# A change to a kernel

A Trainium2 kernel in raw Bass. Each change is traced through the code before it is run; then its result is given, and at the end why.

## The inputs

From the reference program:

~~~python
D_MODEL = 1024
BATCH = 1
SEQ = 256
DEPTH = 2
N_EVEN = (DEPTH + 1) // 2
N_ODD = DEPTH // 2
MLSTM_HEADS = 4
MLSTM_HEAD_DIM = 128
MLSTM_W = MLSTM_HEADS * MLSTM_HEAD_DIM
MLSTM_CHUNK = 128
CONV_K = 4
NSA_HEADS = 8
NSA_GROUPS = 2
NSA_HPG = NSA_HEADS // NSA_GROUPS
NSA_HEAD_DIM = 64
NSA_W = NSA_HEADS * NSA_HEAD_DIM
NSA_KV_W = NSA_GROUPS * NSA_HEAD_DIM
CMP_LEN = 32
CMP_STRIDE = 16
CMP_HIDDEN = 128
SEL_BLOCK = 64
SEL_TOPK = 16
WINDOW = 512
Q_BLOCK = 128
ROPE_THETA = 500000.0
ROPE_DIM = NSA_HEAD_DIM // 4
EVEN_MIX_W = MLSTM_W + NSA_W
MLSTM_SPLITS = (MLSTM_W,) * 5 + (MLSTM_HEADS, MLSTM_HEADS)
NSA_SPLITS = (NSA_W,) + (NSA_KV_W,) * 6 + (3 * NSA_HEADS, NSA_W)
MLSTM_COLS = sum(MLSTM_SPLITS)
NSA_COLS = sum(NSA_SPLITS)
EVEN_IN_COLS = MLSTM_COLS + NSA_COLS
HGRN_HEADS = 8
HGRN_HEAD_DIM = 128
HGRN_W = HGRN_HEADS * HGRN_HEAD_DIM
HGRN_CHUNK = 64
ODD_IN_COLS = 4 * HGRN_W
EPS = 1e-6
NEG = -1e30
DEPTH_2 = 1
N_META = 16
BLOCK = 128
HEAD_DIM = 64
D_FF = 2816
def setup_inputs(seed=0):
    out = dict(first_inputs(seed))
    for name, value in second_inputs(seed + 1).items():
        if name != "x":
            out[name + "_2"] = value
    return out
def setup_inputs(seed=0):
    import zlib
    import numpy as np
    out = dict(_drawn_inputs(seed))
    spreads = {}
    factors = {'mlstm_conv_b': 8.0,
     'mlstm_head_norm': 8.0,
     'nsa_q_norm': 8.0,
     'nsa_k_norm': 8.0,
     'cmp_k_pos': 8.0,
     'cmp_v_pos': 3.322,
     'hgrn_head_norm': 4.989,
     'ffn1_norm_2': 7.26,
     'mix_norm_2': 4.452,
     'rwkv_w_up_2': 4.806,
     'rwkv_k_k_2': 200.0,
     'rwkv_k_a_2': 3.846,
     'rwkv_lnx_w_2': 195.586,
     'rwkv_lnx_b_2': 194.794,
     'ffn2_norm_2': 27.916,
     'final_norm_2': 22.902}
    for name, (base, spread) in spreads.items():
        noise = np.random.default_rng([zlib.crc32(name.encode()), seed]).standard_normal(out[name].shape)
        drawn = base * np.exp(spread * noise) if base else spread * noise
        out[name] = __import__('jax').numpy.asarray(drawn.astype(out[name].dtype))
    for name, factor in factors.items():
        out[name] = (out[name] * factor).astype(out[name].dtype)
    return out
~~~

## The kernel

This version passes the check below. Parts that the changes do not touch are left out, as marked.

~~~python
from contextlib import ExitStack
import numpy as np
import concourse.bass as bass
from concourse import mybir
F32 = mybir.dt.float32
F32R = mybir.dt.float32r
BF16 = mybir.dt.bfloat16
U32 = mybir.dt.uint32
ALU = mybir.AluOpType
ACT = mybir.ActivationFunctionType
AX = mybir.AxisListType
P = 128
D = 1024
KT = D // P
T = 256
TM = 16
TT = T + TM
# ... lines 18 to 23 left out
SLOTS = 4
# ... lines 25 to 32 left out
H_UNITS = 32
# ... lines 34 to 38 left out
U_C = U_E + C_AFTER
U_EO = U_E + E_UNITS + C_UNITS
U_H = U_EO + KT
U_HO = U_H + H_UNITS
U_F1 = U_HO + KT
U_P = U_F1 + GU_UNITS + DN_UNITS
U_PO = U_P + P_UNITS
# ... lines 46 to 51 left out
ATT_AT = {j: p for p, j in enumerate((18, 19, 20, 21, 22, 23, 25, 27, 28))}
CMP_AT = {19: 0, 21: 1}
ML_AT = {j: m for m, j in enumerate(range(29, 34))}
EO_HALVES = ((4, 5, 6, 7), (0, 1, 2, 3))
PO_HALVES = ((0, 1, 2, 3), (4, 5, 6, 7))
# ... lines 57 to 63 stand in the diff
V_LOWS = tuple(V_LOW_AT.values())
P_RWKV = [12, 13, 4, 5, 6, 7, 0, 1, 2, 3] + [None] * 12 + [8, 9, 10, 11]
P_STICK = [None] * 10 + [(n, j) for j in range(4) for n in "qkv"] + [None] * 4
P_OWNER = "".join("a" if t is None else "v" for t in P_RWKV)
P_Z = {12: 0, 15: 1, 18: 2, 21: 3}
P_VT = {13: 0, 16: 1, 19: 2, 22: 3}
G_E = 0
G_EO = G_E + E_UNITS
G_H = G_EO + KT
G_HO = G_H + H_UNITS
G_F1 = G_HO + KT
G_P = G_F1 + GU_UNITS + KT
# ... lines 76 to 79 left out
MM_BANKS = 4
def chunk_bank(c):
    return (2, 3, 6, 7)[c]
def drained(owner, g):
    return OWNER[:g + 1].count(owner)
# ... lines 85 to 87 left out
    at, out = 0, {}
# ... lines 89 to 106 left out
def constants():
# ... lines 108 to 119 left out
    def rope(pos):
        half = 8
# ... lines 122 to 181 left out
    at = [0]
# ... lines 183 to 206 left out
    for half in EO_HALVES:
# ... lines 208 to 227 left out
    for half in PO_HALVES:
# ... lines 229 to 274 left out
    x_t = f["x"][0].T.reshape(KT, P, T).transpose(1, 0, 2)
    meta_t = f["meta_tokens_2"].T.reshape(KT, P, TM).transpose(1, 0, 2)
    x_in = np.concatenate([meta_t, x_t], 2)
    return {"stream": stream, "vec": vec, "row": row, "mat": mat, "cst": constants(),
            "x": np.ascontiguousarray(x_in, np.float32)}
ONCE = {
    "TensorE": (
        "small_t", "bcum", "gate_rows", "dup_done", "nqk_ss", "nqk_rot", "hx_t", "w2_done", "kc_ss", "kc_rot",
        "cmp_s", "mh_ss", "hg_o", "hg_o2", "hg_ss", "hg_ss2", "lora_w", "lora_a", "kk_ss", "bonus", "g_out"),
    "ScalarE": (
        "lb_e", "log1p", "nqk_sq", "hx_sq", "hx_th", "hx_f", "kc_sq", "kc_rs", "gates_th", "nz_th", "cmp_e", "qk_th",
        "mh_sq", "mh_rs", "hg_sq", "hg_sq2", "hg_rs", "hg_rs2",
        "lora_th", "g_th", "decay_th", "a_th", "kk_sq", "kk_rs", "e_c", "e_cx", "e_nc", ),
    "VectorE": (
        "lb_arg", "logf", "hx_arg", "gelu_ready", "kc_n", "kc_ready", "cmp_sub", "cmp_p",
        "kk_raw", "kk_n2", "cum", "cum_x", "bonus_in", "g_in", "bonus_out"),
}
def groups_at(b):
    return (0, 1, 2) if b < TM else (0, 1)
def level_count(li, g):
# ... lines 295 to 297 left out
NORMS = ("norm0", "norm1", "ffn1", "mix", "ffn2", "final")
LATE = ("ffn1", "ffn2")
TINY = 2e-38
SUMMED = {"norm0": 7, "norm1": 5, "ffn1": 7, "mix": 5, "ffn2": 7, "final": 5}
def sums_up_to(tag):
    return sum(SUMMED[n] - 1 for n in NORMS[:NORMS.index(tag) + 1])
def used_by(g):
    if G_E <= g < G_E + E_UNITS:
        return even_unit(g - G_E) + 1
    for g0, u0 in ((G_EO, U_EO), (G_PO, U_PO)):
        if g0 <= g < g0 + KT:
            return u0 + 4 + (g - g0) // 2 + 1
    for g0, u0, n in ((G_H, U_H, H_UNITS), (G_HO, U_HO, KT),
                      (G_F1, U_F1, GU_UNITS), (G_P, U_P, P_UNITS), (G_F2, U_F2, GU_UNITS)):
        if g0 <= g < g0 + n:
            return u0 + (g - g0) + 1
    g0, u0 = (G_F1, U_F1) if g < G_P else (G_F2, U_F2)
    m = g - g0 - GU_UNITS
    return u0 + GU_UNITS + (FT * (m + 1) - 1) // KT + 1
def program(nc, stream, vec_d, row_d, mat_d, cst_d, x_d, out_d):
    with ExitStack() as ctx:
# ... lines 319 to 321 left out
        def S(name):
            for engine, names in ONCE.items():
                if name in names:
                    name = engine + "_once"
            if name not in sems:
                sems[name] = ctx.enter_context(nc.semaphore(name))
            return sems[name]
        def once(name):
            for names in ONCE.values():
                if name in names:
                    return S(name), names.index(name) + 1
# ... lines 333 to 335 left out
        aH = sb("aH", [P, KT, TT], F32R)
        aL = sb("aL", [P, KT, TT], F32R)
# ... lines 338 to 341 left out
        mixT = sb("mixT", [P, KT, TT], at=own)
        own.close()
        fxH = sb("fxH", [P, KT, TT], F32R)
        fxL = sb("fxL", [P, KT, TT], F32R)
# ... lines 346 to 349 left out
        eps = sb("eps", [P, 6])
# ... lines 351 to 355 left out
        ps = ctx.enter_context(nc.psum_tensor("ps", [P, 8, 512], F32))
# ... lines 357 to 405 left out
        fQ = sb("fQ", [P, 8, T], at=hg)
        fZ = mixT[:, :, TM:TT]
# ... lines 408 to 410 left out
        dif = sb("dif", [P, 2, 8 * T], at=hg)
# ... lines 412 to 459 left out
        tailV = tail[:, 256:320]
        mx.close()
        def late_tile(m):
            return ps[:, 4 + m % 2, 0:T]
# ... lines 464 to 470 stand in the diff
            at = CST[name]
            return cst[0:rows, at:at + n] if at < CST1 else cst1[0:rows, at - CST1:at - CST1 + n]
        def mid(ap, n):
            return ap.unsqueeze(1).broadcast_to([ap.shape[0], n, ap.shape[-1]])
        def end(ap, n):
            return ap.unsqueeze(2).broadcast_to([ap.shape[0], ap.shape[1], n])
        def in_order(eng, own):
            n = {}
            def step(ins, sem=own):
                key = next((e for e, names in ONCE.items() if sem in names), sem)
                n[key] = n.get(key, 0) + 1
                assert key == sem or once(sem)[1] == n[key], sem
                ins.then_inc(S(sem), 1)
                eng.wait_ge(S(sem), n[key])
# ... lines 485 to 487 left out
        def _(sp):
# ... lines 489 to 506 left out
            for k in range(0, KT, 2):
                sp.wait_ge(S("norm_h"), (len(NORMS) - 1) * KT + k + 2)
# ... lines 509 to 511 left out
        def _(pool):
            def low(s, u):
                pool.wait_ge(S("w_high"), u + 1)
                nc.gpsimd.tensor_tensor(wlo[:, s, :], ring[:, s, :], whi[:, s, :].bitcast(F32),
                                        ALU.subtract).then_inc(S("w_split"), 1)
# ... lines 517 to 526 left out
            def decays(lev):
# ... lines 528 to 535 left out
                nc.gpsimd.tensor_tensor(d[:, :, :, b:], cv[:, :, :, b:], ends, ALU.subtract).then_inc(S("lev_d"), 1)
# ... lines 537 to 554 left out
            for j in range(20, H_UNITS):
                if j in DECAYS_AT:
                    decays(DECAYS_AT[j])
                if j in V_LOWS:
                    pool.wait_ge(S("w_split"), U_H + j)
# ... lines 560 to 569 left out
        def _(pe):
            def mm(out, lhsT, rhs, start=True, stop=True):
                return nc.tensor.matmul(out, lhsT, rhs, start=start, stop=stop, skip_group_check=True)
            def mm3(out, l_high, l_low, r_high, r_low, start, stop):
                mm(out, l_high, r_high, start, False)
                mm(out, l_high, r_low, False, False)
                return mm(out, l_low, r_high, False, stop)
            def weights(u):
                pe.wait_ge(S("w_split"), u + 1)
                return [w[:, u % SLOTS, :].rearrange("p (k n) -> p k n", n=P) for w in (whi, wlo)]
            def bank(g):
                if g >= MM_BANKS:
# ... lines 582 to 592 stand in the diff
                xh, xl = acts(tag)
                parts = [weights(u + j) + [bank(g + j)] for j in range(2)]
                for k in range(KT):
                    pe.wait_ge(S(ready[0]), ready[1] + k + 1)
                    for wh, wl, b in parts:
                        m = mm3(ps[:, b, 0:TT - t0], wh[:, k, :], wl[:, k, :], xh[:, k, t0:TT], xl[:, k, t0:TT],
                                k == 0, k == KT - 1)
                        if k == KT - 1:
                            m.then_inc(S("w_used"), 1)
            def token_pair(u, g, ready):
# ... lines 603 to 605 left out
                wh, wl = [w[:, u % SLOTS:u % SLOTS + 2, :] for w in (whi, wlo)]
                for tt in range(2):
                    for k in range(KT):
                        pe.wait_ge(S(ready[0]), ready[1] + k + 1)
# ... lines 610 to 612 left out
                m.then_inc(S("w_used"), 2)
# ... lines 614 to 630 left out
            def even_in():
                ready = ("norm_h", 0)
# ... lines 633 to 677 left out
            def doubled():
                pe.wait_ge(S("drained_a"), drained("a", G_E + E_KC + 1))
# ... lines 680 to 683 left out
            def compress():
                pe.wait_ge(S("xc_ready"), 10)
                for kind in range(2):
                    for half in range(2):
                        wh, wl = weights(U_C + 2 * kind + half)
# ... lines 689 to 692 left out
                        m.then_inc(S("w_used"), 1)
            def small_columns():
                pe.wait_ge(S("consts_in"), 64)
                pe.wait_ge(S("drained_a"), drained("a", G_E + E_SMALL))
# ... lines 697 to 718 left out
            def forget_sums():
# ... lines 720 to 722 left out
                mm(ps[:, 4, 4:8], C("ones"), gl[:, 3, 0:4], False, True).then_inc(S("bcum"), 1)
# ... lines 724 to 745 left out
            def mlstm_back(h):
                pe.wait_ge(S("mlstm_st"), h + 1)
                if h == 0:
                    pe.wait_ge(S("att_o"), 8)
                    pe.wait_ge(S("drained_v"), drained("v", G_E + E_V + 3))
# ... lines 751 to 758 left out
            def head_squares():
                pe.wait_ge(*once("mh_sq"))
                for h in range(4):
                    m = mm(ps[:, 4 + h, 0:T], C("ones"), rs[:, h, :])
                m.then_inc(S("mh_ss"), 1)
            def compressed_scores():
# ... lines 765 to 771 left out
                m.then_inc(S("cmp_s"), 1)
# ... lines 773 to 812 left out
            def outputs(p):
# ... lines 814 to 820 left out
                for turn in range(qt + 1):
                    t = p if p < 4 else 4 + 2 * (p - 4) + turn
                    pe.wait_ge(S("att_pt"), t + 1)
                    for n, (kind, st, g) in enumerate(blocks(p, turn)):
                        m = mm(ps[64 * g:64 * g + 64, 7, 0:P], vsw[:, kind, st, 64 * g:64 * g + 64], pt[:, t % 2, n * P:(n + 1) * P],
# ... lines 826 to 834 stand in the diff
                        wh, wl = weights(U_EO + 4 * h + m)
                        b = bank(G_EO + m) if h == 0 else (G_EO + m) % MM_BANKS
                        for i in range(2):
                            for n, k in enumerate(half):
                                pe.wait_ge(S("mix_split"), 4 * h + n + 1)
                                last = mm3(ps[:, b, i * T:(i + 1) * T], wh[:, 4 * i + n, :], wl[:, 4 * i + n, :],
                                           fxH[:, k, TM:TT], fxL[:, k, TM:TT], h == 0 and i == 0 and n == 0, h == 1 and n == 3)
                            if h == 0 and m == 1 and i == 0:
                                head_squares()
                        last.then_inc(S("w_used"), 1)
# ... lines 845 to 851 stand in the diff
                        feature_tile(U_H + j, G_H + j, TM, ready)
                    if j in LEVEL_AT:
                        level(LEVEL_AT[j])
            def level(lev):
                q = qkl[:, lev % 2, :].rearrange("p (h t w) -> p h t w", h=8, t=2)
                pe.wait_ge(S("lev_qk"), lev + 1)
                if lev < 8:
                    for j in range(16):
                        h, tt = j // 2, j % 2
                        key = q[:, h, tt, :] if lev else fK[:, h, tt * P:(tt + 1) * P]
                        query = q[:, h, tt, :] if lev else fQ[:, h, tt * P:(tt + 1) * P]
                        if lev and j % 4 == 0:
                            pe.wait_ge(S("lev_a"), 4 * (lev - 1) + j // 4 + 1)
                        m = mm(ps[:, 4 + j // 4, (j % 4) * P:(j % 4 + 1) * P], key, query)
                        if j % 4 == 3:
                            m.then_inc(S("lev_s"), 1)
                else:
                    for h in range(8):
                        if h % 4 == 0:
                            pe.wait_ge(S("lev_a"), 4 * 7 + h // 4 + 1)
                        m = mm(ps[:, 4 + h // 4, (h % 4) * P:(h % 4 + 1) * P], q[:, h, 0, :], q[:, h, 1, :])
# ... lines 873 to 880 stand in the diff
                    mm(o[:, P:T], v0, hX[:, h, :], True, False)
                    m = mm(o[:, P:T], v1, hA[:, h, 1, :], False, True)
# ... lines 883 to 896 stand in the diff
                def gate_up(it, f4):
                    for j in range(2 * f4, 2 * f4 + 2):
                        pe.wait_ge(S("w_split"), it * 8 + (u0 + j + 1))
                        pe.wait_ge(S("drained_v"), it * 8 + (d0 + j - 3))
                        s = (u0 + j) % SLOTS
                        for k in range(KT):
                            at = slice(k * P, (k + 1) * P)
                            m = mm3(ps[:, (g0 + j) % MM_BANKS, 0:TT - c0], whi[:, s, at], wlo[:, s, at], xh[:, k, c0:TT], xl[:, k, c0:TT],
                                    k == 0, k == KT - 1)
                        m.then_inc(S("w_used"), 1)
                if tag == "ffn1":
                    pe.wait_ge(S("meta_lo"), KT)
                feature_pair(u0, g0, c0, ("norm_h", NORMS.index(tag) * KT), tag)
                norm(tag, TT - c0)
# ... lines 911 to 917 left out
                for m in range(KT):
                    b = bank(g0 + GU_UNITS + m)
                    for k in range(FT):
                        n = m * FT + k
                        u = u0 + GU_UNITS + n // KT
                        if n % KT == 0:
                            wh, wl = weights(u)
                        if m == 0:
                            pe.wait_ge(S("drained_v"), d0 + 2 * k + 2)
                        last = mm3(ps[:, b, 0:TT - c0], wh[:, n % KT, :], wl[:, n % KT, :], fH[:, k, c0:TT], fL[:, k, c0:TT],
                                   k == 0, k == FT - 1)
                        if n % KT == KT - 1:
                            last.then_inc(S("w_used"), 1)
            def mixed(h, m):
                wh, wl = weights(U_PO + 4 * h + m)
                b = (G_PO + m) % MM_BANKS
                for i in range(2):
                    for n, k in enumerate(PO_HALVES[h]):
                        pe.wait_ge(S("mix_split"), 2 * KT + 4 * h + n + 1)
                        last = mm3(ps[:, b, i * T:(i + 1) * T], wh[:, 4 * i + n, :], wl[:, 4 * i + n, :],
                                   aH[:, k, TM:TT], aL[:, k, TM:TT], h == 0 and i == 0 and n == 0, h == 1 and n == 3)
                last.then_inc(S("w_used"), 1)
# ... lines 940 to 943 left out
                    feature_tile(U_P + j, G_P + j, 0, ("norm_h", 3 * KT))
# ... lines 945 to 954 left out
            def decay_rates():
# ... lines 956 to 958 left out
                m.then_inc(S("lora_w"), 1)
            def learning_rates():
# ... lines 961 to 963 left out
                m.then_inc(S("lora_a"), 1)
            def key_lengths():
# ... lines 966 to 969 left out
                m.then_inc(S("kk_ss"), 1)
            def stick_logits(m):
                pe.wait_ge(S("drained_a"), drained("a", G_P + 11 + 3 * m))
# ... lines 973 to 981 left out
                for lo, hi in ((0, 128), (272, 400), (416, 432)):
                    for e in range(2):
                        last = mm(ps[:, 4 + e, lo:hi], ident_bf[:], notyet_bf[:, 0:hi - lo], False, False)
                last.then_inc(S("sb_z"), 1)
            def stick_values(j, g):
                pe.wait_ge(S("drained_a"), drained("a", g))
# ... lines 988 to 992 left out
            def stick_sums(m):
                pe.wait_ge(S("sb_sp"), m + 1)
                for e in range(2):
# ... lines 996 to 1001 left out
                    last = mm(z[:, 416:432], C("nge"), s[:, 416:432], False, True)
                last.then_inc(S("sb_rest"), 1)
            def stick_outputs(m):
# ... lines 1005 to 1008 left out
                for lo, a0, a1, k in ((0, 0, 272, 0), (128, 272, 416, 1), (256, 416, 432, 2)):
                    for e in range(2):
                        at = (2 * m + e) * 64
                        last = mm(ps[64 * e:64 * e + 64, 7, lo:272], sbvt[:, k, at:at + 64], zA[:, e, a0:a1], k == 0, k == 2)
                last.then_inc(S("sb_av"), 1)
            def rwkv():
# ... lines 1015 to 1036 left out
                pe.wait_ge(S("drained_v"), drained("v", G_P + P_UNITS - 1))
# ... lines 1038 to 1122 left out
                for c in range(4):
# ... lines 1124 to 1128 left out
                    for j in whole:
                        for a in range(2):
                            hh, h = slice((2 * j + a) * 64, (2 * j + a) * 64 + 64), 8 * p + 2 * j + a
                            k0, k1 = [tokb[halves[e], w, p * 512:(p + 1) * 512][:, hh] for w in range(2)]
# ... lines 1133 to 1190 left out
                m.then_inc(S("bonus"), 1)
# ... lines 1192 to 1198 left out
                m.then_inc(S("g_out"), 1)
# ... lines 1200 to 1221 left out
        def _(act):
            step, act_n = in_order(act, "act_step")
            def func(out, in_, f, sem="act_step", **kw):
                step(nc.scalar.activation(out, in_, f, **kw), sem)
            LOG_EXP = "natural_log_exp_and_others"
            EXP_TANH = "exp_and_others"
            def square(tag, k, c0, n):
                if tag in LATE:
                    act.wait_ge(S("resid_x"), LATE.index(tag) * KT + k + 1)
                    func(acts(tag)[0][:, k, TM:TT], late_tile(k), ACT.Identity, "norm_hi", scale=V(tag, k))
                elif tag != "norm0":
                    act.wait_ge(S(before_norm[tag][0]), before_norm[tag][1] + k + 1)
                func(sq_sum(tag, n) if k == 0 and tag != "norm0" else sq[:, k, 0:n], xT[:, k, c0:c0 + n], ACT.Square, "norm_sq")
            def meta_high():
                for k in range(KT):
                    func(acts("ffn1")[0][:, k, 0:TM], xT[:, k, 0:TM], ACT.Identity, "meta_hi", scale=V("ffn1", k))
            def norm(tag, n):
                act.wait_ge(S("norm_ss"), NORMS.index(tag) + 1)
                func(rstd[:, 0:n], ps[:, 7, 0:n], ACT.Ln, scale=1.0 / D, bias=eps[:, 0:1])
                func(rstd[:, 0:n], rstd[:, 0:n], ACT.Exp, "norm_rstd", scale=-0.5)
                if tag == "norm0":
                    high(1)
                if tag in ("norm0", "norm1", "mix"):
# ... lines 1245 to 1254 stand in the diff
                    act.wait_ge(S(f"x_in{k // 2}"), 16)
                    square("norm0", k, TM, T)
                high(0)
                act.wait_ge(S("setup"), 6)
# ... lines 1259 to 1263 left out
            def squares_behind(tag, u0, n_units, g0, c0, n):
                nc.scalar.preload_act_table_set(LOG_EXP)
                k = 0
                for u in range(u0, u0 + n_units):
                    while k < KT and used_by(g0 + k) <= u + 1:
                        square(tag, k, c0, n)
# ... lines 1270 to 1277 left out
            def ahead(u, it=0):
                if u + SLOTS >= N_UNITS:
                    return
                v = u + SLOTS
                act.wait_ge(S("w_used"), it * 8 + (u + 1))
                high(v, it)
            def high(v, it=0):
                act.wait_ge(S(f"w_ready{v % SLOTS}"), it * (8 // SLOTS * 16) + 16 * (v // SLOTS + 1))
                nc.scalar.activation(whi[:, v % SLOTS, :], ring[:, v % SLOTS, :], ACT.Copy).then_inc(S("w_high"), 1)
# ... lines 1287 to 1289 left out
            before_norm = {"norm1": ("drained_v", drained("v", G_EO - 1)), "ffn1": ("drained_v", drained("v", G_HO - 1)),
                           "mix": ("drained_v", drained("v", G_F1 + GU_UNITS - 1)), "ffn2": ("drained_v", drained("v", G_PO - 1)),
                           "final": ("drained_v", drained("v", G_F2 + GU_UNITS - 1))}
            def drain(g, out, width=T, bias=None, rows=P):
                act.wait_ge(S("w_used"), used_by(g))
                kw = {"bias": bias} if bias is not None else {}
                func(out, ps[0:rows, g % MM_BANKS, 0:width], ACT.Identity, "drained_a", **kw)
            def even_in():
# ... lines 1298 to 1306 left out
                for j in range(E_UNITS):
                    if E_QK <= j < E_QK + 8:
                        convolved(j)
                    elif E_OWNER[j] == "a":
                        drain(G_E + j, dst[j], bias=V("ev_b", j))
# ... lines 1312 to 1315 left out
                    last = ATT_AT.get(j) == 8
# ... lines 1317 to 1328 left out
                    if j == 25:
                        act.wait_ge(S("drained_v"), drained("v", G_E + E_QK + 7))
# ... lines 1331 to 1341 left out
            def memory_out():
# ... lines 1343 to 1346 left out
                act.wait_ge(*once("mh_ss"))
# ... lines 1348 to 1351 left out
                for h in range(4):
                    act.wait_ge(S("mix_x"), h + 5)
                    func(fxH[:, h, TM:TT], ps[:, 4 + h, 0:T], ACT.Copy, "mix_hi")
            def convolved(j):
                g, m = G_E + j, j - E_QK
                now = ps[:, g % MM_BANKS, 0:T]
                act.wait_ge(S("w_used"), used_by(g))
# ... lines 1359 to 1405 left out
            def mlstm(m):
# ... lines 1407 to 1411 left out
                if m < 4:
# ... lines 1413 to 1417 left out
                    func(mE[:, m % 2, T:T + P], ps[:, 5, T:T + P], ACT.Exp, "mlstm_e", scale=-1.0,
                         bias=gl[:, 5, 4 + m:5 + m])
            def weighted(p, turn):
# ... lines 1421 to 1424 left out
                func(pt[:, t % 2, :], ps[:, 6, :], ACT.Copy, "att_pt")
            def attend(p):
                if p >= 1:
                    for turn in range(1 if p <= 4 else 2):
                        weighted(p, turn)
                if p < 8:
                    nk = P * (p // 4 + 1)
                    act.wait_ge(S("att_max"), p + 1)
                    for g in range(2):
                        for kind in range(2):
                            func(prob[:, p % 2, g, kind * T:kind * T + nk], ps[:, 4 + g, kind * T:kind * T + nk], ACT.Exp, "att_exp",
                                 bias=pst[:, p % 2, 0, 2 * g + kind:2 * g + kind + 1],
# ... lines 1437 to 1443 stand in the diff
                    ahead(U_H + j)
                    act.wait_ge(S("w_used"), used_by(G_H + j))
                    if j < H_Q:
                        func(now, now, ACT.Tanh, "f_th", scale=0.5, bias=V("fp_b", j))
                    elif j < H_Z0:
                        if j >= 11:
                            gate_tanh(j - H_Q)
                    elif j == H_Z0 or j >= H_Z1:
                        m = 0 if j == H_Z0 else j - H_Z1 + 1
                        func(now, now, ACT.Identity, bias=V("z_b", m))
                        func(fZ[:, m, :], now, ACT.Tanh, "z_th", scale=0.5)
# ... lines 1455 to 1458 left out
            def logarithms(part):
                gates, keys = [ps[:, 4 + 2 * i:6 + 2 * i, :].rearrange("p a b -> p (a b)") for i in range(2)]
                half = lambda t, i: t[:, 4 * i:4 * i + 4, :].rearrange("p a b -> p (a b)")
                if part == 0:
                    nc.scalar.preload_act_table_set(LOG_EXP)
                    act.wait_ge(S("drained_v"), drained("v", G_H + 7))
# ... lines 1465 to 1479 left out
            def powers(levels):
                for lev in [n + 1 for n in levels]:
                    b = (LEVELS + (P,))[lev - 1]
                    d, o = [t.rearrange("p (n w) -> p n w", w=2 * b) for t in (dif[:, (lev - 1) % 2, :], qkl[:, lev % 2, :])]
# ... lines 1484 to 1489 left out
                    else:
                        cv = fC.rearrange("p (n w) -> p n w", w=2 * b)
                        act.wait_ge(S("lev_qk"), lev - 1)
                        for n in range(8):
                            func(o[:, n, 0:b], fLK[:, n, 0:b], ACT.Exp, "lev_e" if n == 7 else "act_step", bias=cv[:, n, b - 1:b])
                        func(d[:, :, b:], cv[:, :, b:], ACT.Exp, "lev_e")
            def hgrn():
                nc.scalar.preload_act_table_set(LOG_EXP)
                meta_high()
                for i in range(2):
# ... lines 1500 to 1511 stand in the diff
                    ahead(u0 + 2 * f4, it)
                    act.wait_ge(S("ffn_gate"), it * 4 + (first + f4 + 1))
                    act.wait_ge(S("drained_v"), it * 8 + (d0 + 2 * f4 + 1 - 8))
                    nc.scalar.activation(fth[:, f4, c0:TT], ps[:, (g0 + 2 * f4) % MM_BANKS, 0:TT - c0], ACT.Tanh,
                                         scale=0.5).then_inc(S("ffn_th"), 1)
                    ahead(u0 + 2 * f4 + 1, it)
# ... lines 1518 to 1523 left out
            def mixer_in():
                def lora():
                    act.wait_ge(S("drained_v"), drained("v", G_P + 1))
                    func(pr[0:32, 12, 1:1 + TT], pr[0:32, 12, 1:1 + TT], ACT.Tanh, "lora_th")
                    func(pr[:, 13, 1:1 + TT], pr[:, 13, 1:1 + TT], ACT.Tanh, "g_th", scale=0.5)
                def decay_rates():
                    act.wait_ge(*once("lora_w"))
                    for j in range(4):
                        func(pD[:, j, :], ps[:, 4 + j, 0:TT], ACT.Tanh, "decay_th" if j == 3 else "act_step", scale=0.5, bias=V("w0", j))
                def learning_rates():
                    act.wait_ge(*once("lora_a"))
# ... lines 1535 to 1556 left out
                for j in range(P_UNITS):
                    act.wait_ge(S("w_used"), used_by(G_P + j))
                    now = ps[:, (G_P + j) % MM_BANKS, 0:TT]
                    if P_RWKV[j] is None:
                        kind, m = P_STICK[j]
                        func(stick[kind][:, m, 0:TT], now, ACT.Copy, "drained_a", scale=0.125 if kind == "q" else 1.0)
                    else:
                        if n_shift == 0:
                            act.wait_ge(S("sb_pad"), 3)
                        if n_shift >= 4:
                            before = [g for g in range(j) if P_RWKV[g] is not None][n_shift - 4]
                            act.wait_ge(S("drained_v"), drained("v", G_P + before))
# ... lines 1569 to 1656 left out
        def _(dve):
            step, dve_n = in_order(dve, "dve_step")
            def tt(out, a, b, op, sem="dve_step"):
                step(nc.vector.tensor_tensor(out, a, b, op), sem)
            def ts(out, a, s1, s2, op0, op1=None, sem="dve_step"):
                if op1 is None:
                    step(nc.vector.tensor_scalar(out, a, s1, s2, op0), sem)
                else:
                    step(nc.vector.tensor_scalar(out, a, s1, s2, op0, op1), sem)
            def stt(out, a, s, b, op0, op1, sem="dve_step"):
                step(nc.vector.scalar_tensor_tensor(out=out, in0=a, scalar=s, in1=b, op0=op0, op1=op1), sem)
# ... lines 1668 to 1674 left out
            def norm(tag, c0, n, w):
# ... lines 1676 to 1686 left out
                for j in range(KT + lag):
                    if j < KT:
                        nc.vector.scalar_tensor_tensor(out=hT[:, j, c0:c0 + n], in0=xT[:, j, c0:c0 + n], scalar=V(w, j),
                                                       in1=rstd[:, 0:n], op0=ALU.mult, op1=ALU.mult)\
                            .then_inc(S("norm_x" if split else "norm_h"), 1)
# ... lines 1692 to 1695 left out
                    if split and j >= lag:
                        k = j - lag
                        dve.wait_ge(S("norm_hi"), i + k + 1)
                        nc.vector.tensor_tensor(aL[:, k, c0:c0 + n], hT[:, k, c0:c0 + n], aH[:, k, c0:c0 + n].bitcast(F32),
                                                ALU.subtract).then_inc(S("norm_h"), 1)
                dve.wait_ge(S("norm_h"), i + KT)
                dve_n["norm_h"] = i + KT
                dve_n["norm_h"] = i + KT
            def mix_low(n, k, c0):
                dve.wait_ge(S("mix_hi"), n)
                tt(aL[:, k, c0:TT], mixT[:, k, c0:TT], aH[:, k, c0:TT].bitcast(F32), ALU.subtract, "mix_split")
            def mix_split(k, c0):
# ... lines 1708 to 1718 left out
            def scaled_vectors():
                tt(lbs[:, 0, :], vec[:, VEC["lb0"]:VEC["lb0"] + 8], vec[:, VEC["lb1"]:VEC["lb1"] + 8], ALU.subtract, "lb_arg")
                for name, n, f in (("w0", 8, 0.5), ("mnorm", 4, 0.25), ("hnorm", 8, 0.5), ("nqk", 4, 0.125), ("fp_b", 8, 0.5)):
                    ts(vec[:, VEC[name]:VEC[name] + n], vec[:, VEC[name]:VEC[name] + n], f, None, ALU.mult, sem="setup")
                ts(vec[:, VEC["nmu"]:VEC["nmu"] + 14], vec[:, VEC["mu"]:VEC["mu"] + 14], -1.0, 1.0, ALU.mult, ALU.add, sem="setup")
            def drain_pair(g, outs, off):
                dve.wait_ge(S("w_used"), used_by(g + 1))
                for j, out in enumerate(outs):
                    src = ps[:, (g + 1) % MM_BANKS, :].rearrange("p (t u n) -> p t u n", t=2, u=2)[:, :, j, :]
                    tt(out, src, mid(row[:, off + j * P:off + (j + 1) * P], 2), ALU.add, "drained_v")
            def convolved(j):
                g, m = G_E + j, j - E_QK
                dve.wait_ge(S("conv_start"), m + 1)
                for tap in range(3):
                    lag = 3 - tap
                    stt(qk[:, m, lag:T], ps[:, g % MM_BANKS, 0:T - lag], V("conv_w", 4 * m + tap), qk[:, m, lag:T], ALU.mult, ALU.add,
                        "drained_v" if tap == 2 else "dve_step")
            def even_in():
                between = {4: (small_columns,), 5: (forget,), 6: (gate_columns,), 8: (gate_maxima, compress), 10: (normalized, hidden),
                           11: (rotated,), 14: (kc_n,), 15: (kc_rot,), 16: (gated,), 18: (compressed,)}
                for j in range(E_UNITS):
# ... lines 1740 to 1756 left out
                    if j == 32:
                        for n in range(4):
                            at = mixT[:, 4 + n, TM:TT]
                            dve.wait_ge(S("mix_hi"), n + 1)
                            tt(fxL[:, 4 + n, TM:TT], at, fxH[:, 4 + n, TM:TT].bitcast(F32), ALU.subtract, "mix_split")
                dve.sem_inc(S("mix_x"), 4)
# ... lines 1763 to 1765 left out
                dve.wait_ge(*once("mh_sq"))
                stt(hm[:], th[:, 0:4, :], 1.0, hm[:], ALU.add, ALU.mult)
                tt(hm[:], hm[:], oz[:, 4:8, :], ALU.mult)
                dve.wait_ge(*once("mh_rs"))
                now = lambda h: ps[:, 4 + h, 0:T]
                for h in range(5):
                    if h < 4:
                        stt(now(h), hm[:, h, :], V("mnorm", h), now(h), ALU.mult, ALU.mult, "mix_x")
                    if h >= 1:
                        dve.wait_ge(S("mix_hi"), h + 4)
# ... lines 1776 to 1850 left out
            def compressed():
                dve.wait_ge(*once("cmp_s"))
# ... lines 1853 to 1891 left out
            def residual(tag, g0, c0, scale=1.0):
                wide = TT if tag in ("ffn1", "mix") else T
                for m in range(KT + 1):
                    if m < KT:
                        dve.wait_ge(S("w_used"), used_by(g0 + m))
# ... lines 1897 to 1900 left out
                        if tag in LATE:
                            stt(late_tile(m), out, scale, xT[:, m, c0:TT], ALU.mult, ALU.add, "drained_v")
                            step(nc.vector.tensor_copy(xT[:, m, c0:TT], late_tile(m)), "resid_x")
                        else:
                            stt(xT[:, m, c0:TT], out, scale, xT[:, m, c0:TT], ALU.mult, ALU.add, "drained_v")
# ... lines 1906 to 1914 left out
                stt(low, late_tile(k), V(tag, k), high.bitcast(F32), ALU.mult, ALU.subtract, "norm_h")
# ... lines 1916 to 1920 left out
            def hgrn_in():
                for j in range(8):
# ... lines 1923 to 1928 left out
                    ts(fK[:, j, :], now, 1.0, lbs[:, 3, j:j + 1], ALU.subtract, ALU.mult, "f_ready")
                    ts(fF[:, j, :], now, lbs[:, 1, j:j + 1], lbs[:, 2, j:j + 1], ALU.mult, ALU.add, "drained_v")
                for m in range(9):
                    if m < 8:
                        now = ps[:, (G_H + H_Q + m) % MM_BANKS, 0:T]
                        dve.wait_ge(S("w_used"), used_by(G_H + H_Q + m))
                        ts(now, now, V("qp_b", m), None, ALU.add, sem="q_biased")
# ... lines 1936 to 1939 left out
                    if m >= 1:
                        twice_gated(G_H + H_Q + m - 1, fQ[:, m - 1, :], "q_th", m - 1)
                dve.sem_inc(S("lev_qk"), 1)
                dve_n["lev_qk"] = 1
                for j in range(H_Z0, H_UNITS):
# ... lines 1945 to 1951 stand in the diff
                        products(LEVEL_AT[j] + 1)
                        banks_of(LEVEL_AT[j])
                    if j in V_LOW_AT:
                        low_of_unit(V_LOW_AT[j])
            def sums_of_logarithms(i):
# ... lines 1957 to 1959 left out
                step(nc.vector.tensor_tensor_scan(sums, dif[:, 0, 0:4 * T], gates, 0.0, ALU.mult, ALU.add), "f_scan")
                dve.wait_ge(S("k_log"), i + 1)
                tt(fLK[:, 4 * i:4 * i + 4, :], keys.rearrange("p (a b) -> p a b", a=4), sums.rearrange("p (a b) -> p a b", a=4),
                   ALU.subtract, "key_log")
            def low_of_unit(j):
                u = U_H + j
                dve.wait_ge(S("w_high"), u + 1)
                tt(wlo[:, u % SLOTS, :], ring[:, u % SLOTS, :], whi[:, u % SLOTS, :].bitcast(F32), ALU.subtract, "w_split_v")
            def twice_gated(g, out, ready, m):
                dve.wait_ge(S(ready), m + 1)
                stt(out, out, 1.0, ps[:, g % MM_BANKS, 0:T], ALU.add, ALU.mult, "drained_v")
            def banks_of(lev):
                for j in range(4):
# ... lines 1973 to 1975 left out
                    if lev == 0:
                        v = lambda ap: ap.rearrange("p (n w) -> p n w", n=4)
                        tt(v(out), v(src), mid(C("ident"), 4), ALU.mult, "lev_a")
                    else:
# ... lines 1980 to 1982 left out
                        step(nc.vector.copy_predicated(v(out, 4), m.bitcast(U32), v(src, 4)), "lev_a")
            def products(lev):
                b = (LEVELS + (P,))[lev - 1]
                view = lambda ap: ap.rearrange("p (n w) -> p n w", w=2 * b)
                d, o = view(dif[:, (lev - 1) % 2, :]), view(qkl[:, lev % 2, :])
                flat = lambda t: view(t[:].rearrange("p a b -> p (a b)"))
                dve.wait_ge(S("lev_e"), 2 * lev)
                tt(o[:, :, b:], d[:, :, b:], flat(fQ)[:, :, b:], ALU.mult, "lev_qk")
            def hgrn():
# ... lines 1992 to 2009 stand in the diff
                    half, prod = fhalf[:, c0:TT], ps[:, (g0 + 2 * f4 + 1) % MM_BANKS, 0:TT - c0]
                    gate = ps[:, (g0 + 2 * f4) % MM_BANKS, 0:TT - c0]
                    dve.wait_ge(S("w_used"), it * 8 + (u0 + 2 * f4 + 1))
                    nc.vector.tensor_tensor(gate, gate, rstd[:, 0:TT - c0], ALU.mult).then_inc(S("ffn_gate"), 1)
                    dve.wait_ge(S("ffn_th"), it * 4 + (first + f4 + 1))
                    dve.wait_ge(S("drained_v"), it * 8 + (d0 + 2 * f4))
                    nc.vector.scalar_tensor_tensor(out=half, in0=fth[:, f4, c0:TT], scalar=1.0,
                                                   in1=gate, op0=ALU.add,
                                                   op1=ALU.mult).then_inc(S("drained_v"), 1)
                    dve.wait_ge(S("drained_v"), it * 8 + (d0 + 2 * f4 + 1))
                    dve.wait_ge(S("w_used"), it * 8 + (u0 + 2 * f4 + 2))
                    nc.vector.tensor_tensor(prod, half, prod, ALU.mult).then_inc(S("ffn_act"), 1)
                    dve.wait_ge(S("ffn_act"), it * 4 + (first + f4 + 1))
                    nc.vector.tensor_copy(fH[:, f, c0:TT], prod).then_inc(S("ffn_hi"), 1)
                    dve.wait_ge(S("ffn_hi"), it * 4 + (first + f4 + 1))
                    nc.vector.tensor_tensor(fL[:, f, c0:TT], prod, fH[:, f, c0:TT].bitcast(F32),
                                            ALU.subtract).then_inc(S("drained_v"), 1)
                    dve.wait_ge(S("drained_v"), it * 8 + (d0 + 2 * f4 + 2))
# ... lines 2028 to 2032 left out
                dve.wait_ge(S("drained_v"), d0 + GU_UNITS)
                dve_n["drained_v"] += GU_UNITS
                residual("mix" if first == 0 else "final", g0 + GU_UNITS, c0, 0.25)
            def mixer_in():
                k = pr[:, 4:8, 1:1 + TT]
                flat = lambda t: t[:].rearrange("p a b -> p (a b)")
                def raw_keys():
                    for j in range(4):
                        ts(pK[:, j, :], k[:, j, :], V("k_k", j), None, ALU.mult, sem="kk_raw" if j == 3 else "dve_step")
# ... lines 2042 to 2047 left out
                def key_lengths():
                    dve.wait_ge(*once("kk_ss"))
                    ts(pT[:], ps[:, 4:8, 0:TT], 1e-24, None, ALU.max, sem="kk_n2")
# ... lines 2051 to 2086 left out
                for j in range(P_UNITS):
                    i = P_RWKV[j]
                    if i is not None:
                        dve.wait_ge(S("shift"), n_shift + 1)
                        stt(pr[:, i, 1:1 + TT], ps[:, (G_P + j) % MM_BANKS, 0:TT], V("nmu", i), pS[:, n_shift % 4, 0:TT],
                            ALU.mult, ALU.add, "drained_v")
# ... lines 2093 to 2101 left out
            def rwkv():
# ... lines 2103 to 2115 left out
                second = C("rlev", 6 * 64)[:, 0:64].bitcast(U32)
# ... lines 2117 to 2170 left out
                dve.wait_ge(*once("bonus"))
# ... lines 2172 to 2176 left out
                dve.wait_ge(*once("g_out"))
# ... lines 2178 to 2215 left out
~~~

## The check

Each version is built for the chip and then run in the instruction-level simulator with its race detector on. The run must end, and the outputs must be finite and agree with the reference within bounds. A version can fail by a data race, a semaphore race, a deadlock, NaN or inf, wrong values, a read of memory that it has not written, or a refusal by the build. The simulator fills memory that was never written with NaN and refuses most reads of bytes that still belong to an earlier tile. The race detector takes semaphore waits and drains, with what follows from them, as order. Queue order serves between TensorE's matmuls and transposes, except in the row-tile case below; on another engine it does not order a compute instruction's write after an earlier compute instruction's read, whatever the distance. It also counts as data races, when nothing orders them, two engines on one PSUM bank and 32-partition quadrant, reads included; two matmuls from different row tiles of one tiling mode into one bank and quadrant; and two Pool instructions in which different Q7 cores both read or both write the same 16 partitions, the cores being counted from each operand's start partition. A wait on an engine's compute instruction covers its earlier compute instructions. Most reads of SBUF or PSUM bytes last written under another tensor's name are refused, padding included.

## Change 1, to the kernel above

~~~diff
--- before.py
+++ after.py
@@ -57,7 +57,7 @@
 H_F, H_Q, H_Z0, H_IV, H_Z1 = 0, 8, 16, 17, 25
 H_OWNER = "v" * 32
 H_PAIRS = (17, 19, 21, 23)
-LEVEL_AT = {18: 0, 20: 1, 22: 2, 24: 3, 26: 4, 27: 5, 29: 6, 30: 7, 31: 8}
+LEVEL_AT = {18: 0, 20: 1, 22: 2, 24: 3, 26: 4, 27: 5, 29: 6, 30: 7}
 POWERS_AT = {16: 0, 18: 1, 20: 2, 22: 3, 24: 4, 26: 5, 27: 6, 29: 7}
 DECAYS_AT = {20: 1, 21: 2, 23: 3, 25: 4, 27: 5, 28: 6, 30: 7}
 V_LOW_AT = {}
@@ -464,7 +464,7 @@
         def sq_sum(tag, n):
             return ps[:, 6 if tag in LATE else 5, 0:n]
         def acts(tag):
-            return (fxH[:], fxL[:]) if tag in ("ffn1", "ffn2") else (aH[:], aL[:])
+            return (fxH[:], fxL[:]) if tag in ("second", "ffn2") else (aH[:], aL[:])
         def V(name, i=0):
             return vec[:, VEC[name] + i:VEC[name] + i + 1]
         def C(name, n=P, rows=P):
@@ -582,11 +582,12 @@
                     who = OWNER[g - MM_BANKS]
                     pe.wait_ge(S("drained_" + who), drained(who, g - MM_BANKS))
                 return g % MM_BANKS
-            def feature_tile(u, g, t0, ready):
+            def feature_tile(u, g, t0, ready, tag=None):
                 (wh, wl), b = weights(u), bank(g)
+                xh, xl = acts(tag)
                 for k in range(KT):
                     pe.wait_ge(S(ready[0]), ready[1] + k + 1)
-                    m = mm3(ps[:, b, 0:TT - t0], wh[:, k, :], wl[:, k, :], aH[:, k, t0:TT], aL[:, k, t0:TT],
+                    m = mm3(ps[:, b, 0:TT - t0], wh[:, k, :], wl[:, k, :], xh[:, k, t0:TT], xl[:, k, t0:TT],
                             k == 0, k == KT - 1)
                 m.then_inc(S("w_used"), 1)
             def feature_pair(u, g, t0, ready, tag=None):
@@ -826,9 +827,9 @@
                                False, turn == qt and n >= 2)
                 m.then_inc(S("att_av"), 1)
             def project(u0, g0, nth, t0):
-                feature_pair(u0, g0, t0, ("mix_split", nth * KT))
+                feature_pair(u0, g0, t0, ("mix_split", nth * KT), "second")
                 for m in range(2, KT):
-                    feature_tile(u0 + m, g0 + m, t0, ("mix_split", nth * KT))
+                    feature_tile(u0 + m, g0 + m, t0, ("mix_split", nth * KT), "second")
             def project_halves():
                 for h, half in enumerate(EO_HALVES):
                     for m in range(4):
@@ -845,7 +846,7 @@
             def hgrn_in():
                 ready = ("norm_h", KT)
                 feature_pair(U_H, G_H, TM, ready)
-                for j in range(2, H_UNITS):
+                for j in range(2, H_UNITS - 1):
                     if j in H_PAIRS:
                         token_pair(U_H + j, G_H + j, ready)
                     elif j - 1 not in H_PAIRS:
@@ -873,8 +874,10 @@
                         if h % 4 == 3:
                             m.then_inc(S("lev_s"), 1)
             def hgrn():
-                pe.wait_ge(S("lev_a"), 4 * 8 + 2)
+                level(8)
                 for h in range(8):
+                    if h in (0, 2):
+                        pe.wait_ge(S("lev_a"), 4 * 8 + h // 2 + 1)
                     o = ps[:, 4 + h // 2, (h % 2) * T:(h % 2 + 1) * T]
                     v0, v1 = [ivt[:, tt, h * P:(h + 1) * P] for tt in range(2)]
                     mm(o[:, 0:P], v0, hA[:, h, 0, :])
@@ -883,14 +886,15 @@
                     if h == 3:
                         m.then_inc(S("hg_o"), 1)
                 m.then_inc(S("hg_o2"), 1)
-                pe.wait_ge(S("drained_v"), drained("v", G_HO - 1))
                 for j in range(4):
                     if j % 2 == 0:
                         pe.wait_ge(*once(("hg_sq", "hg_sq2")[j // 2]))
-                    m = mm(ps[:, j, :], C("ones"), dif[:, 0, j * 512:(j + 1) * 512])
+                        pe.wait_ge(S("hg_pz"), 2 * j + 4)
+                    m = mm(ps[:, 4 + j, :], C("ones"), dif[:, 0, j * 512:(j + 1) * 512])
                     if j == 1:
                         m.then_inc(S("hg_ss"), 1)
                 m.then_inc(S("hg_ss2"), 1)
+                feature_tile(U_H + H_UNITS - 1, G_H + H_UNITS - 1, TM, ("norm_h", KT))
             def ffn(tag, u0, g0, first, c0):
                 d0 = drained("v", g0 - 1)
                 xh, xl = acts(tag)
@@ -1245,10 +1249,10 @@
                     for k in range(KT):
                         act.wait_ge(S("norm_x"), ("norm0", "norm1", "mix").index(tag) * KT + k + 1)
                         func(aH[:, k, TT - n:TT], hT[:, k, TT - n:TT], ACT.Copy, "norm_hi")
-            def mix_high(ready, seen, tiles, c0):
+            def mix_high(ready, seen, tiles, c0, tag=None):
                 for i, k in enumerate(tiles):
                     act.wait_ge(S(ready), seen + i + 1)
-                    func(aH[:, k, c0:TT], mixT[:, k, c0:TT], ACT.Copy, "mix_hi")
+                    func(acts(tag)[0][:, k, c0:TT], mixT[:, k, c0:TT], ACT.Copy, "mix_hi")
             def norm0():
                 nc.scalar.preload_act_table_set(LOG_EXP)
                 for k in range(KT):
@@ -1437,7 +1441,7 @@
                                  accum_out=pst[:, p % 2, 1, 2 * g + kind:2 * g + kind + 1])
             def hgrn_in():
                 nc.scalar.preload_act_table_set(EXP_TANH)
-                for j in range(H_UNITS):
+                for j in range(H_UNITS - 1):
                     now = ps[:, (G_H + j) % MM_BANKS, 0:T]
                     if j == 11:
                         logarithms(3)
@@ -1500,12 +1504,20 @@
                     act.wait_ge(*once(("hg_o", "hg_o2")[i]))
                     func(dif[:, 0, i * 1024:(i + 1) * 1024], ps[:, 4 + 2 * i:6 + 2 * i, :].rearrange("p a b -> p (a b)"), ACT.Square,
                          ("hg_sq", "hg_sq2")[i])
+                second = lambda k0, k1: mix_high("mix_x", KT + k0, range(k0, k1), TM, "second")
                 for i in range(2):
                     act.wait_ge(*once(("hg_ss", "hg_ss2")[i]))
-                    r = dif[:, 1, i * 1024:(i + 1) * 1024]
-                    func(r, ps[:, 2 * i:2 * i + 2, :].rearrange("p a b -> p (a b)"), ACT.Ln, scale=1.0 / P, bias=eps[:, 0:1])
+                    r = ps[:, 4 + 2 * i:6 + 2 * i, :].rearrange("p a b -> p (a b)")
+                    func(r, r, ACT.Ln, scale=1.0 / P, bias=eps[:, 0:1])
                     func(r, r, ACT.Exp, ("hg_rs", "hg_rs2")[i], scale=-0.5)
-                mix_high("mix_x", KT, range(KT), TM)
+                    second(2 * i, 2 * i + 2)
+                second(4, 5)
+                nc.scalar.preload_act_table_set(EXP_TANH)
+                second(5, 6)
+                act.wait_ge(S("z_biased"), 1)
+                func(fZ[:, 7, :], ps[:, (G_HO - 1) % MM_BANKS, 0:T], ACT.Tanh, "z_th", scale=0.5)
+                second(6, 8)
+                ahead(U_HO - 1)
             def ffn(u0, g0, first, c0):
                 d0 = drained("v", g0 - 1)
                 def gate(it, f4):
@@ -1945,7 +1957,7 @@
                     if j in H_PAIRS:
                         m = j - H_IV
                         drain_pair(G_H + j, [ivt[:, :, (m + i) * P:(m + i + 1) * P] for i in range(2)], ROW["iv"] + m * P)
-                    elif j - 1 not in H_PAIRS and j < H_UNITS - 1:
+                    elif j - 1 not in H_PAIRS and j < H_UNITS - 2:
                         m = 0 if j == H_Z0 else j - H_Z1 + 1
                         twice_gated(G_H + j, fZ[:, m, :], "z_th", m)
                     if j in LEVEL_AT and LEVEL_AT[j] < 8:
@@ -1992,18 +2004,45 @@
                 for j in range(2):
                     dve.wait_ge(S("lev_s"), 4 * 8 + j + 1)
                     step(nc.vector.tensor_copy(hX[:, 4 * j:4 * j + 4, :], ps[:, 4 + j, :].rearrange("p (h w) -> p h w", h=4)), "lev_a")
-                twice_gated(G_H + H_UNITS - 1, fZ[:, 7, :], "z_th", 7)
+                twice_gated(G_H + H_UNITS - 2, fZ[:, 6, :], "z_th", 6)
+                head = lambda h: ps[:, 4 + h // 2, (h % 2) * T:(h % 2 + 1) * T]
+                weighted = fQ[:, 7, :]
+                for h in range(KT):
+                    if h % 4 == 0:
+                        dve.wait_ge(*once(("hg_o", "hg_o2")[h // 4]))
+                    if h < 7:
+                        stt(fZ[:, h, :], head(h), V("hnorm", h), fZ[:, h, :], ALU.mult, ALU.mult, "hg_pz")
+                    else:
+                        ts(weighted, head(h), V("hnorm", h), None, ALU.mult, sem="hg_pz")
                 meta_low()
-                for h in range(KT + 1):
-                    at = slice(h * T, (h + 1) * T)
-                    if h in (0, 4):
-                        dve.wait_ge(*once(("hg_rs", "hg_rs2")[h // 4]))
-                        half = slice(h * T, (h + 4) * T)
-                        tt(dif[:, 1, half], dif[:, 1, half], ps[:, 4 + h // 2:6 + h // 2, :].rearrange("p a b -> p (a b)"), ALU.mult)
-                    if h < KT:
-                        stt(mixT[:, h, TM:TT], dif[:, 1, at], V("hnorm", h), fZ[:, h, :], ALU.mult, ALU.mult, "mix_x")
-                    if h >= 1:
-                        mix_low(KT + h, h - 1, TM)
+                def scaled(h):
+                    tt(fZ[:, h, :], fZ[:, h, :], head(h), ALU.mult, "mix_x")
+                def low_part(h):
+                    dve.wait_ge(S("mix_hi"), KT + h + 1)
+                    tt(fxL[:, h, TM:TT], mixT[:, h, TM:TT], fxH[:, h, TM:TT].bitcast(F32), ALU.subtract, "mix_split")
+                dve.wait_ge(*once("hg_rs"))
+                scaled(0)
+                scaled(1)
+                low_part(0)
+                scaled(2)
+                low_part(1)
+                scaled(3)
+                last = ps[:, (G_HO - 1) % MM_BANKS, 0:T]
+                dve.wait_ge(S("w_used"), used_by(G_HO - 1))
+                ts(last, last, V("z_b", 7), None, ALU.add, sem="z_biased")
+                dve.wait_ge(*once("hg_rs2"))
+                scaled(4)
+                low_part(2)
+                scaled(5)
+                low_part(3)
+                low_part(4)
+                scaled(6)
+                tt(weighted, weighted, head(7), ALU.mult)
+                low_part(5)
+                twice_gated(G_HO - 1, fZ[:, 7, :], "z_th", 7)
+                tt(fZ[:, 7, :], fZ[:, 7, :], weighted, ALU.mult, "mix_x")
+                low_part(6)
+                low_part(7)
             def ffn(u0, g0, first, c0):
                 d0 = drained("v", g0 - 1)
                 def pair(it, f4, f):
~~~

### Trace

1. Hunks in order.
 - `LEVEL_AT` loses `31: 8`.
 - `acts` keys the fx pair to "second" and "ffn2", so "ffn1" now gets aH/aL.
 - `feature_tile` takes a tag, and `project` passes "second".
 - PE `hgrn_in` stops at unit 30.
 - PE `hgrn` runs `level(8)` itself, splits the `lev_a` wait, puts the head sums in banks 4-7 behind `hg_sq*` and `hg_pz`, then runs unit 31.
 - `mix_high` takes a tag.
 - ACT `hgrn_in` stops at unit 30.
 - ACT `hgrn` does Ln/Exp in place in banks 4-7, interleaves `second(...)`, the unit 31 tanh and `ahead(U_HO - 1)`.
 - DVE `hgrn_in` drains to unit 29.
 - DVE `hgrn` drains unit 30, weights the heads into fZ and fQ (`hg_pz`), then scales, splits and drains unit 31.

2. Level 8 moved. DVE's filter `LEVEL_AT[j] < 8` already excluded level 8, so dropping the key only removes PE's call. `level(8)` waits `lev_qk` 9 and `lev_a` 29 before bank 4, then 30 before bank 5. Levels 0-7 give 4 × 8 = 32 increments of `lev_a`; the two hX copies give 33 and 34. The DVE copies wait `lev_s` 33 and 34, from the two increments of level 8. No cycle appears.

3. Head outputs. Heads 0 and 1 write bank 4 after `lev_a` 33, that is after the hX copy read bank 4. Head 2 waits 34, after bank 5 was read. Heads 4 and 6 use banks 6 and 7, whose last reads were increments 31 and 32, both covered. hX for heads 4-7 comes with 34. This closes.

4. Can the head sums overwrite an output too early? For j = 0 PE waits `hg_sq` and `hg_pz` 4: ACT has squared banks 4 and 5 and DVE has weighted heads 0-3. For j = 2 it waits `hg_sq2` and `hg_pz` 8. Both readers of each bank are covered before the write, so PE against the readers is ordered.

5. Are the two readers ordered against each other? ACT:
`act.wait_ge(*once(("hg_o", "hg_o2")[i]))` followed by a Square reading `ps[:, 4 + 2 * i:6 + 2 * i, :]`. At i = 0 that is all 128 partitions of banks 4 and 5.
DVE, new:
`dve.wait_ge(*once(("hg_o", "hg_o2")[h // 4]))` followed by `stt(fZ[:, h, :], head(h), V("hnorm", h), fZ[:, h, :], ...)`. Here `head(0)` is bank 4 columns 0-255, `head(1)` the rest, and `head(2)`, `head(3)` are bank 5.
Both engines start from the same `hg_o` increment. What else could order them? DVE's preceding `twice_gated(G_H + H_UNITS - 2, ..., 6)` waits `z_th` 7, which ACT raises in `hgrn_in`, before its Square. ACT waits for no `hg_pz`; its next wait after the Square is `hg_o2`, which PE raises without either reader. DVE waits for no `hg_sq` until the `hg_rs` wait, after all eight weightings. So Square i = 0 and weightings 0-3 are unordered in both directions on banks 4 and 5, every quadrant.

6. The second half is the same: at i = 1 ACT reads banks 6 and 7 after `hg_o2`, and DVE reads heads 4-7 there after `hg_o2`. Before the change DVE touched these banks only after `hg_rs`, which follows the Square through PE's sums, so that order is lost here. The Trainium skill's PSUM page states that a ScalarE read and a VectorE read of one bank and quadrant collide, whether or not the bytes differ. The check counts reads as well.

7. Later uses of banks 4-7. ACT's in-place Ln/Exp follows `hg_ss`; `scaled(0)` to `scaled(3)` follow `hg_rs`, which the Exp over banks 4 and 5 raises. Heads 4-7 follow `hg_rs2`. While DVE reads banks 4 and 5, PE writes 6 and 7. ACT's `second` reads SBUF only. Ordered.

8. Does the interleave hang? `mix_x` stands at 8 before. `second(0, 2)` needs 9 and 10 from `scaled(0)` and `scaled(1)`. `low_part(0)` needs `mix_hi` 9. `second(2, 4)` follows `hg_rs2` and needs 12, from `scaled(3)` issued before DVE waits `hg_rs2`. `low_part(4)` needs `mix_hi` 13, which needs `mix_x` 13 from `scaled(4)`. `low_part(5)` needs 14, supplied by `second(5, 6)`. ACT then waits `z_biased`, raised after unit 31 on PE; PE issues that once its sums are out. `z_th` 8 releases the last drain, and `mix_x` 16 releases `second(6, 8)`. No cycle.

9. Unit 31. `bank` waits for the drain of unit 27, done in DVE `hgrn_in`. Its activations are aH/aL columns TM to TT. `meta_high` now writes aH columns 0 to TM, so these are disjoint. `z_th` index 7 is raised as the eighth increment, and `drained_v` still rises for 30, then 31.

10. fxH/fxL as the second mixer's operands: columns TM:TT of tile k are written by `second` and `low_part` before `mix_split` lets `project` read them. Earlier PE readers in `project_halves` lie before these in PE's order and are covered by the later PE semaphores ACT waits on. The ffn1 late high parts now go to aH; `resid_x` comes only after projections use `w_used` beyond unit 31. Whether other left-out lines touch fx under the old tag is not shown.

11. Forecast: counts and the interleave hold, while the Square and the new weighting of banks 4-7 share only a common start. No semaphore orders these reads, on any schedule, so the race detector should report a PSUM bank conflict between ScalarE and VectorE first. Values would likely agree otherwise.

Verdict before the run: it fails with a data race (chance of passing: 5 in 100).

### Result

The version failed with a data race.

~~~text
PsumBankConflict: PSUM bank conflict (core 0): Activation READ(ps) and the earlier DVE READ(ps) both use PSUM bank 4, partitions 0-31, and nothing orders them: the earlier instruction is DVE instruction #328 and engine Activation is only synchronized with DVE instructions through #326.
Prior Instruction I-11183 : DVE TensorScalarPtr wait:S[TensorE_once]>=13 out=[dt.float32@mixT_set+16:[[2176, 128], [1, 256]]] in=[dt.float32@ps_set+2048:[[4096, 128], [1, 256]], dt.float32@vec_set+174:[[270, 128], [1, 1]], dt.float32@mixT_set+16:[[2176, 128], [1, 256]]] op0=AluOpType.mult reverse0=False op1=AluOpType.mult reverse1=False apply_transpose=False is_tensor_scalar_addr=False is_scalar_tensor_tensor=True is_tensor_tensor_scan=False negate_second_output=False  update:S[hg_pz]++1
Current Instruction I-9354 : ACT Activation wait:S[TensorE_once]>=13 out=[dt.float32@dif_set:[[4096, 128], [1, 1024]]] in=[dt.float32@ps_set+2048:[[4096, 128], [1, 1024]], 0, 1, 0] func=ActivationFunctionType.Square  update:S[ScalarE_once]++1
~~~

## Trying a fix

Steps 5 and 6 found it: DVE #328, an `hg_pz` weighting, and ACT's Square both wait for `TensorE_once` 13, which is `hg_o`, on bank 4; ACT has synchronised with DVE only through #326. The `hg_o2` pair needs the same order: let DVE wait for `hg_sq` and `hg_sq2`.

~~~diff
--- before.py
+++ after.py
@@ -2010,5 +2010,5 @@
                 for h in range(KT):
                     if h % 4 == 0:
-                        dve.wait_ge(*once(("hg_o", "hg_o2")[h // 4]))
+                        dve.wait_ge(*once(("hg_sq", "hg_sq2")[h // 4]))
                     if h < 7:
                         stt(fZ[:, h, :], head(h), V("hnorm", h), fZ[:, h, :], ALU.mult, ALU.mult, "hg_pz")
~~~

Each Square waits for PE's heads, so its increment orders both the head outputs and ACT's read before DVE's weighting. PE still waits for `hg_pz` before the sums overwrite the banks. No semaphore gains or loses an increment, and no Square waits for a weighting, so no cycle arises. The remaining risk is a fault that the first one hid, in the moved unit 31 or in left-out users of the fx pair; the printed counts agree. Chance of passing: 84 in 100.

The patched version passed the check.

The run confirms that the Square-then-weighting order cures the fault and that no second one was hidden behind it, though the patched version was not run on a chip. It gives up the overlap of each Square with the weightings of its half. Heads 0 and 1, in bank 4, also wait while the Square reads bank 5; one Square per bank would narrow that. PE's `hg_sq` waits, now implied by `hg_pz`, remain harmless.

## Why change 1 failed

Two engines may not read one PSUM bank and quadrant without an order between them, as the check's text and the Trainium skill's PSUM page have it. Before the change, the later wait for `hg_rs` gave that order, through the Square and PE's sums.

That page measures a ScalarE read with a VectorE read as an error, mostly with wrong data, so on a chip the result could be wrong where the reads overlap. The failing version was not run on one.

The trace in hindsight. Step 5 decided the case, and the result names exactly its pair, on bank 4. Step 6 on the other half rests on reasoning alone, because the run stopped at bank 4 and the patch mended both halves at once.

One sentence of step 6 overstates: "DVE touched these banks only after `hg_rs`". Before the change, the `hX` copies already read banks 4 and 5, and the level reads in `banks_of` come earlier too. The words hold for the head outputs.

The counts that carry the interleave agree with the code: `lev_a` 33 and 34, `hg_pz` 4 and 8, `z_th` 7, `mix_x` 9 to 16, `mix_hi` 13 and 14. The patched version keeps that interleave and ran to the end, which settles step 8 on hangs and step 10's doubt about left-out uses of fx, in the simulator.

To carry over. When a change gives a second engine its own early read of a PSUM result, check for a wait between the two readers themselves, per bank and quadrant. A shared wait on the producer does not order them, and the Trainium skill counts two reads as a collision.
